# A change to a kernel

A Trainium2 kernel in Tile for eight cores. Each change is traced through the code before it is run; then its result is given, and at the end why.

## The reference

~~~python
import math
import jax, jax.numpy as jnp
from jax import lax
import numpy as np
D_MODEL = 2048
BATCH = 1
SEQ = 256
DEPTH = 1
CHUNK = 64
EPS = 1e-6
MIX_WIDTH = D_MODEL
RET_HEAD_DIM = 128
RET_WIDTH = MIX_WIDTH // 2
RET_HEADS = RET_WIDTH // RET_HEAD_DIM
ROPE_BASE = 10000.0
SWA_HEAD_DIM = 64
SWA_WIDTH = MIX_WIDTH - RET_WIDTH
SWA_HEADS = SWA_WIDTH // SWA_HEAD_DIM
SWA_GQA_RATIO = 8
SWA_KV_HEADS = SWA_HEADS // SWA_GQA_RATIO
SWA_WINDOW = 128
WINDOW_CHUNKS = SWA_WINDOW // CHUNK
RET_COLS = 4 * RET_WIDTH
SWA_Q_COLS = SWA_HEADS * SWA_HEAD_DIM
SWA_KV_COLS = SWA_KV_HEADS * SWA_HEAD_DIM
SWA_COLS = SWA_Q_COLS + 2 * SWA_KV_COLS
IN_COLS = RET_COLS + SWA_COLS
D_FF = ((8 * D_MODEL // 3 + 255) // 256) * 256
CONV_WIDTH = 3
NEG_INF = -1e30
kernel_name = "hybrid_retention_swa_sink_convglu"
def rms_norm(x, g):
    xf = x.astype(jnp.float32)
    y = xf * lax.rsqrt(jnp.mean(xf * xf, axis=-1, keepdims=True) + EPS)
    return (y * g.astype(jnp.float32)).astype(x.dtype)
def rotary(x, pos):
    d = x.shape[-1]
    half = d // 2
    inv_freq = ROPE_BASE ** (-jnp.arange(half, dtype=jnp.float32) / half)
    ang = pos[:, None] * inv_freq[None, :]
    cos = jnp.cos(ang)[None, :, None, :]
    sin = jnp.sin(ang)[None, :, None, :]
    xf = x.astype(jnp.float32)
    x1, x2 = xf[..., :half], xf[..., half:]
    return jnp.concatenate([x1 * cos - x2 * sin, x1 * sin + x2 * cos], axis=-1).astype(x.dtype)
def retention(q, k, v, g, gn_gain):
    B, T, H, d = q.shape
    NC = T // CHUNK
    log_gamma = jnp.log1p(-jnp.exp2(-5.0 - jnp.arange(H, dtype=jnp.float32)))
    idx = jnp.arange(CHUNK, dtype=jnp.float32)
    decay_intra = jnp.exp(log_gamma[:, None, None] * jnp.abs(idx[:, None] - idx[None, :]))
    decay_q = jnp.exp((idx[:, None] + 1.0) * log_gamma[None, :])
    decay_k = jnp.exp((CHUNK - 1.0 - idx)[:, None] * log_gamma[None, :])
    decay_chunk = jnp.exp(CHUNK * log_gamma)
    qc = q.reshape(B, NC, CHUNK, H, d)
    kc = k.reshape(B, NC, CHUNK, H, d)
    vc = v.reshape(B, NC, CHUNK, H, d)
    s = jnp.einsum('bnqhd,bnkhd->bnhqk', qc, kc) * decay_intra[None, None]
    o_intra = jnp.einsum('bnhqk,bnkhe->bnqhe', s, vc)
    def step(S, inp):
        qi, ki, vi = inp
        o = jnp.einsum('bqhd,bhde->bqhe', qi, S) * decay_q[None, :, :, None]
        S = S * decay_chunk[None, :, None, None] + jnp.einsum(
            'bkhd,bkhe->bhde', ki * decay_k[None, :, :, None], vi)
        return S, o
    S0 = jnp.zeros((B, H, d, d), jnp.float32)
    xs = (jnp.moveaxis(qc, 1, 0), jnp.moveaxis(kc, 1, 0), jnp.moveaxis(vc, 1, 0))
    _, o_inter = lax.scan(step, S0, xs)
    o = (o_intra + jnp.moveaxis(o_inter, 0, 1)).astype(jnp.float32).reshape(B, T, H, d)
    mu = jnp.mean(o, axis=-1, keepdims=True)
    var = jnp.mean(jnp.square(o - mu), axis=-1, keepdims=True)
    on = ((o - mu) * lax.rsqrt(var + EPS)).reshape(B, T, H * d) * gn_gain.astype(jnp.float32)
    return (jax.nn.silu(g.astype(jnp.float32)) * on).astype(q.dtype)
def swa_sink_attention(q, k, v, sinks):
    B, T, Hq, d = q.shape
    Hkv = k.shape[2]
    G = Hq // Hkv
    NC = T // CHUNK
    W = WINDOW_CHUNKS
    qc = q.reshape(B, NC, CHUNK, Hkv, G, d)
    kc = k.reshape(B, NC, CHUNK, Hkv, d)
    vc = v.reshape(B, NC, CHUNK, Hkv, d)
    pad = ((0, 0), (W - 1, 0), (0, 0), (0, 0), (0, 0))
    kp = jnp.pad(kc, pad)
    vp = jnp.pad(vc, pad)
    kb = jnp.concatenate([kp[:, j:j + NC] for j in range(W)], axis=2)
    vb = jnp.concatenate([vp[:, j:j + NC] for j in range(W)], axis=2)
    key_chunk = jnp.arange(NC)[:, None] - (W - 1) + (jnp.arange(W * CHUNK) // CHUNK)[None, :]
    valid = key_chunk >= 0
    s = jnp.einsum('bnqhgd,bnkhd->bhgnqk', qc, kb).astype(jnp.float32) * (d ** -0.5)
    s = jnp.where(valid[None, None, None, :, None, :], s, NEG_INF)
    sink = sinks.astype(jnp.float32).reshape(Hkv, G)[None, :, :, None, None, None]
    m = jnp.maximum(jnp.max(s, axis=-1, keepdims=True), sink)
    p = jnp.exp(s - m)
    denom = jnp.sum(p, axis=-1, keepdims=True) + jnp.exp(sink - m)
    pn = (p / denom).astype(v.dtype)
    o = jnp.einsum('bhgnqk,bnkhd->bnqhgd', pn, vb)
    return o.reshape(B, T, Hq * d)
def causal_depthwise_conv(a, w, b):
    F = a.shape[-1]
    y = lax.conv_general_dilated(
        a, w.reshape(CONV_WIDTH, 1, F).astype(a.dtype),
        window_strides=(1,), padding=[(CONV_WIDTH - 1, 0)],
        dimension_numbers=('NWC', 'WIO', 'NWC'), feature_group_count=F)
    return y + b
def setup_float32(seed: int = 0) -> dict:
    key = jax.random.key(0)
    ks = jax.random.split(key, 13)
    f32 = jnp.float32
    nrm = lambda k, shape: jax.random.normal(k, shape, f32)
    return {
        "x": nrm(ks[0], (BATCH, SEQ, D_MODEL)),
        "ln1": 1.0 + 0.02 * nrm(ks[1], (DEPTH, D_MODEL)),
        "w_in": nrm(ks[2], (DEPTH, D_MODEL, IN_COLS)) * D_MODEL ** -0.5,
        "b_swa": 0.02 * nrm(ks[3], (DEPTH, SWA_COLS)),
        "ret_gn": 1.0 + 0.02 * nrm(ks[4], (DEPTH, RET_WIDTH)),
        "sinks": nrm(ks[5], (DEPTH, SWA_HEADS)),
        "w_out": nrm(ks[6], (DEPTH, MIX_WIDTH, D_MODEL)) * MIX_WIDTH ** -0.5,
        "ln2": 1.0 + 0.02 * nrm(ks[7], (DEPTH, D_MODEL)),
        "w_ffn_in": nrm(ks[8], (DEPTH, D_MODEL, 2 * D_FF)) * D_MODEL ** -0.5,
        "conv_w": nrm(ks[9], (DEPTH, CONV_WIDTH, D_FF)) * CONV_WIDTH ** -0.5,
        "conv_b": 0.02 * nrm(ks[10], (DEPTH, D_FF)),
        "w_ffn_out": nrm(ks[11], (DEPTH, D_FF, D_MODEL)) * D_FF ** -0.5,
        "ln_f": 1.0 + 0.02 * nrm(ks[12], (D_MODEL,)),
    }
def reference_float32(x, ln1, w_in, b_swa, ret_gn, sinks, w_out, ln2, w_ffn_in, conv_w, conv_b, w_ffn_out, ln_f):
    B, T, _ = x.shape
    pos = jnp.arange(T, dtype=jnp.float32)
    for l in range(DEPTH):
        h = rms_norm(x, ln1[l])
        p = h @ w_in[l]
        rq, rk, rv, rg = jnp.split(p[..., :RET_COLS], 4, axis=-1)
        sp = p[..., RET_COLS:] + b_swa[l]
        sq = sp[..., :SWA_Q_COLS]
        sk = sp[..., SWA_Q_COLS:SWA_Q_COLS + SWA_KV_COLS]
        sv = sp[..., SWA_Q_COLS + SWA_KV_COLS:]
        rq = rotary(rq.reshape(B, T, RET_HEADS, RET_HEAD_DIM), pos) * (RET_HEAD_DIM ** -0.5)
        rk = rotary(rk.reshape(B, T, RET_HEADS, RET_HEAD_DIM), pos)
        rv = rv.reshape(B, T, RET_HEADS, RET_HEAD_DIM)
        r_out = retention(rq, rk, rv, rg, ret_gn[l])
        s_out = swa_sink_attention(
            sq.reshape(B, T, SWA_HEADS, SWA_HEAD_DIM),
            sk.reshape(B, T, SWA_KV_HEADS, SWA_HEAD_DIM),
            sv.reshape(B, T, SWA_KV_HEADS, SWA_HEAD_DIM),
            sinks[l])
        mix = jnp.concatenate([r_out, s_out.astype(r_out.dtype)], axis=-1)
        x = x + mix @ w_out[l]
        h = rms_norm(x, ln2[l])
        u = h @ w_ffn_in[l]
        a, b = jnp.split(u, 2, axis=-1)
        a = causal_depthwise_conv(a, conv_w[l], conv_b[l])
        x = x + (jax.nn.gelu(a, approximate=False) * b) @ w_ffn_out[l]
    return rms_norm(x, ln_f)
_drawn_inputs = setup_float32
def setup_float32(seed=0):
    import zlib
    import numpy as np
    out = dict(_drawn_inputs(seed))
    spreads = {}
    factors = {'ln1': 2.961,
     'b_swa': 12.85,
     'ret_gn': 6.66,
     'sinks': 64.0,
     'ln2': 10.507,
     'conv_b': 14.99,
     'ln_f': 8.467}
    for name, (base, spread) in spreads.items():
        noise = np.random.default_rng([zlib.crc32(name.encode()), seed]).standard_normal(out[name].shape)
        drawn = base * np.exp(spread * noise) if base else spread * noise
        out[name] = __import__('jax').numpy.asarray(drawn.astype(out[name].dtype))
    for name, factor in factors.items():
        out[name] = (out[name] * factor).astype(out[name].dtype)
    return out
def setup_inputs():
    return {k: jnp.asarray(v).astype(jnp.bfloat16) for k, v in setup_float32(0).items()}
def reference(**inputs):
    out = reference_float32(**{k: v.astype(jnp.float32) for k, v in inputs.items()})
    return jax.tree.map(lambda v: v.astype(jnp.bfloat16), out)
~~~

## The kernel

This version passes the check below. Parts that the changes do not touch are left out, as marked.

~~~python
import contextlib
import ml_dtypes
import numpy as np
import concourse.bass as bass
from concourse import mybir
from concourse.kernels.custom_comms.operand import DstId, remote_transfer
from concourse.libnrt import PhysicalAddress, get_dma_mask_from_physical, logical_to_physical_core_id
ACT = mybir.ActivationFunctionType
ALU = mybir.AluOpType
AXX = mybir.AxisListType.X
BF = mybir.dt.bfloat16
F32 = mybir.dt.float32
R8 = ("core_a", "core_b", "hbm")
C8 = ("hbm", "core_a", "core_b")
EPS = 1e-6
D = 2048
KT = 16
KI = 8
FS = 704
NB = 6
GROUPS = ((0, 128), (128, 64), (192, 64))
def col_block(r):
    return (r % 2) * 4 + r // 2
# ... lines 24 to 37 left out
def _tables():
# ... lines 39 to 56 left out
    NEG = -1e30
# ... lines 58 to 63 left out
def kernel(tc, ins, outs):
# ... lines 65 to 69 left out
    dim_d = nc.inline_tensor(bf(np.concatenate([dec_np, np.tile(im_np, (8, 1))], axis=1)), name="dim_tab")
    x = ins["x"]
    w_in = ins["w_in"]
    POOL = mybir.EngineType.Pool
    SYNC = mybir.DependencyInfo(mybir.DependencyClass.Sync, mybir.DependencyReason.DATA)
    with contextlib.ExitStack() as es:
# ... lines 76 to 78 left out
        cp = es.enter_context(tc.sbuf_pool(name="consts", bufs=1))
        sp = es.enter_context(tc.sbuf_pool(name="acts", bufs=1))
        tp = es.enter_context(tc.sbuf_pool(name="tmp", bufs=2))
        pp = es.enter_context(tc.psum_pool(name="ps", bufs=1))
        def bank(i, shape, dt, name):
            return pp.tile(shape, dt, tag=f"bank{i}", name=name)
        xn = [sp.tile([128, 1024], BF, name=f"xn{h}") for h in range(2)]
        idb_t = cp.tile([128, 128], BF, name="idb")
        idb = idb_t[:]
        vec = cp.tile([8, 128], BF, name="vec")
# ... lines 89 to 92 left out
        pid_sp = nc.sync.partition_id()
        win = wp.tile([128, KI, 6, 256], BF, tag="big", name="win")
        pair = pid_sp // 2
        wsrc = w_in[0, :, 0:5120].rearrange("(k p) (g m c) -> k p g m c", p=128, m=4, c=256)
        for k in range(KI):
            if k % 2 == 0:
                (nc.sync if k else nc.scalar).dma_start(out=win[:, k : k + 2, 5, :], in_=w_in[0, 128 * k : 128 * k + 256, 5120:5376].rearrange("(k p) c -> p k c", p=128))
            nc.sync.dma_start(out=win[:, k, 0:5, :], in_=wsrc[k, :, :, bass.ds(pair, 1), :].rearrange("p g m c -> p (g m) c"))
        queue = []
        def later(dst, src):
            queue.append((dst, src))
        gate = []
        def issue(n):
            for dst, src in queue[:n]:
                d = nc.sync.dma_start(out=dst, in_=src)
                for g in gate:
                    tc.add_manual_dep(d.ins, g.ins.name, SYNC, reason="load after an exchange")
                gate.clear()
            del queue[:n]
        tf = cp.tile([128, 384], F32, name="tf")
        later(tf[:], tf_d[:, :])
        cs = tf[:, 0:256].rearrange("p (h a c) -> p h a c", h=2, a=2)
        idf = tf[:, 256:384]
        dim_t = cp.tile([128, 1028], BF, name="dim")
        dec, im = dim_t[:, 0:256], dim_t[:, 256:1028]
        later(dim_t[:], dim_d[bass.ds(pid_sp * 128, 128), :])
        masks = [im[:, 128:386].rearrange("p (a b) -> p a b", a=2), im[:, 386:772].rearrange("p (a b) -> p a b", a=2)]
        wo = wp.tile([128, KT, 256], BF, name="wo")
        wout = [(wo[:, k0 : k0 + 4, :], ins["w_out"][0, 128 * k0 : 128 * k0 + 512, :].rearrange("(k p) c -> p k c", p=128)) for k0 in range(0, 16, 4)]
        later(*wout[0])
        bsw = cp.tile([128, 256], BF, name="bsw")
        kvh = pid_sp // 4
        later(bsw[:, 0:128], ins["b_swa"][0, bass.ds(pid_sp * 128, 128)].partition_broadcast(128))
        kvb = ins["b_swa"][0, 1024:1280].rearrange("(a c) -> a c", a=2)
        later(bsw[:, 128:256].rearrange("p (a c) -> p a c", a=2), kvb[:, bass.ds(kvh * 64, 64)].partition_broadcast(128))
        snk = cp.tile([128, 2], BF, name="snk")
        later(snk[:], ins["sinks"][0, :].partition_broadcast(128))
        n_tables = len(queue)
        for w in wout[1:]:
            later(*w)
        cvw = cp.tile([4, FS], BF, name="cvw")
        l2r = cp.tile([2, 128], BF, name="l2r")
        gnr = cp.tile([1, 128], BF, name="gnr")
        lnf = cp.tile([128, 256], BF, name="lnf")
        small = [
            (gnr[:], ins["ret_gn"][0:1, :]),
            (cvw[0:3, :], ins["conv_w"][0, :, :]),
            (cvw[3:4, :], ins["conv_b"][0:1, :]),
            (l2r[:], ins["ln2"][0, :].rearrange("(k p) -> k p", p=128)),
            None,
            None,
            (lnf[:], ins["ln_f"][:].partition_broadcast(128)),
        ]
        wf = wp.tile([128, KT, 2, FS], BF, name="wf")
        for c0, c1, n in ((0, 384, 2), (384, 704, 4)):
            for k0 in range(0, 16, n):
                for ab in range(2):
                    src = ins["w_ffn_in"][0, 128 * k0 : 128 * (k0 + n), bass.ds(pid_sp * FS + (5632 * ab + c0), c1 - c0)]
                    later(wf[:, k0 : k0 + n, ab, c0:c1], src.rearrange("(k p) c -> p k c", p=128))
        first = queue[n_tables + 3 :]
        del queue[n_tables + 3 :]
        queue.extend(d or first.pop(0) for d in small)
        queue.extend(first)
        wz = cp.tile([128, 512], BF, name="wz")
        nc.vector.memset(wz[:], 0.0)
        def warm(ps, n):
            for _ in range(n):
                nc.tensor.matmul(ps, lhsT=wz[:, 0:128], rhs=wz[:, 0 : ps.shape[1]], start=True, stop=True)
        warm(bank(5, [128, 512], F32, "warm0")[:], 4)
        vt0 = cp.tile([128, 8], F32, name="vt0")
        def rsqrt_into(out, ms):
            return nc.gpsimd.tensor_tensor(out=out, in0=ms, in1=nhalf[:, 0 : ms.shape[1]], op=ALU.pow)
        ssqr = sp.tile([128, 2], F32, name="ssqr")
        prec = [sp.tile([128, 768], BF, name=f"prec{h}") for h in range(2)]
        mixall = [sp.tile([128, 8, 2, 128], BF, name=f"mixall{h}") for h in range(2)]
        hall = [sp.tile([128, 8, 2, 128], BF, name=f"hall{h}") for h in range(2)]
        sqall = [sp.tile([128, 8], F32, name=f"sqall{h}") for h in range(2)]
        gall = [[sp.tile([128, 8, 2, 128], BF, name=f"gall{h}{i}") for i in range(3)] for h in range(2)]
        fin = [sp.tile([128, 8, 256], BF, name=f"fin{h}") for h in range(2)]
        finq = [sp.tile([128, 24], F32, name=f"finq{h}") for h in range(2)]
        shared = [ssqr, *prec, *mixall, *hall, *sqall, *gall[0], *gall[1], *fin, *finq]
        cc = es.enter_context(tc.collective(replica_groups=[list(range(8))], shared_outs=[t[:] for t in shared], sems=17))
        def core_of(arm, rank):
            node = arm.logical - arm.logical % 8
            pa = PhysicalAddress.from_phys(logical_to_physical_core_id(node + rank, 0, trn_type="TRN2"))
            return pa, get_dma_mask_from_physical(arm.pa.phys, pa.phys)
        def to_partner(*sends):
            for arm in tc.SwitchCoreId([POOL], n=128):
                pa, mask = core_of(arm, arm.logical % 8 ^ 1)
                nq = bin(mask).count("1")
                for dst, src, sem in sends:
                    cc.remote_dma_fused(
                        [remote_transfer(dst_ids=[DstId(rid=pa.rid, pnc=pa.pnc)], dma_engine_mask=mask, remote_sem=cc.sems[sem].sem, src=src, dst=dst)]
                    )
            for dst, src, sem in sends:
                cc.wait_inc(cc.sems[sem], nq, acquire=[dst])
        def allgather(dst, src, sem):
            n = cc.remote_dma_broadcast_einops(dst, src, remote_sem=cc.sems[sem], repeat="R p f -> S p R f")
            cc.wait_inc(cc.sems[sem], n, acquire=[dst])
        ssq = sp.tile([128, 2], F32, name="ssq")
        xT = []
        for h in range(2):
            junk = tp.tile([128, 1024], BF, tag="junk", bufs=1, name=f"junk{h}")
            nc.scalar.activation(junk[:], xn[h][:], ACT.Square, accum_out=ssq[:, h : h + 1])
            t = sp.tile([128, KI, 128], BF, name=f"xT{h}")
            for q in range(0, KI, 4):
                ps = bank((7, 6, 5, 7)[2 * h + q // 4], [128, 4, 128], BF, f"xtp{h}{q}")
                for k in range(q, q + 4):
                    nc.tensor.transpose(ps[:, k - q, :], xn[h][:, 128 * k : 128 * k + 128], idb)
                if h == 0 and q == 0:
                    vps = bank(2, [128, 8], BF, "vps")
                    nc.tensor.transpose(vps[:], vec[:], idb[0:8, 0:8])
                    nc.vector.tensor_copy(vt0[:], vps[:])
                nc.vector.tensor_tensor(out=t[:, q : q + 4], in0=ps[:], in1=vt0[:, q : q + 4].unsqueeze(2).to_broadcast([128, 4, 128]), op=ALU.mult)
            xT.append(t)
        to_partner((ssqr[:], ssq[:], 12))
        for h in range(2):
            nc.vector.memset(fin[h][:], 0.0)
            nc.vector.memset(finq[h][:], 0.0)
        ones_b = cp.tile([128, 1], BF, name="ones_b")
        nc.vector.memset(ones_b[:], 1.0)
        ones_f = cp.tile([128, 128], F32, name="ones_f")
        nc.vector.memset(ones_f[:], 1.0)
        nhalf = cp.tile([128, 2], F32, name="nhalf")
        nc.vector.memset(nhalf[:], -0.5)
        ss1 = sp.tile([128, 2], F32, name="ss1")
        nc.vector.tensor_tensor(out=ss1[:], in0=ssq[:], in1=ssqr[:], op=ALU.add)
        ms1 = sp.tile([128, 2], F32, name="ms1")
        nc.vector.tensor_scalar(out=ms1[:], in0=ss1[:], scalar1=1.0 / D, scalar2=EPS, op0=ALU.mult, op1=ALU.add)
        rsq1 = sp.tile([128, 2], F32, name="rsq1")
        rsqrt_into(rsq1[:], ms1[:])
        rsq1h = sp.tile([128, 2], F32, name="rsq1h")
        nc.vector.tensor_scalar(out=rsq1h[:], in0=rsq1[:], scalar1=0.5, scalar2=None, op0=ALU.mult)
        rs1 = [rsq1[:, h : h + 1] for h in range(2)]
        rs1h = [rsq1h[:, h : h + 1] for h in range(2)]
        csr = []
        issue(n_tables)
        def rope_table(h):
            c = sp.tile([128, 2, 64], F32, name=f"csr{h}")
            nc.vector.tensor_scalar(out=c[:], in0=cs[:, h], scalar1=rs1[h], scalar2=None, op0=ALU.mult)
            csr.append(c)
        own = (pid_e % 2) * 128
        oth = 128 - own
        kvc = (pid_e // 4) * 64
        P1, P2, PO = [], [], []
        for h in range(2):
            PO.append(bank(3 * h, [128, 4, 128], F32, f"PO_{h}"))
            P2.append(bank(3 * h + 1, [128, 512], F32, f"P2_{h}"))
            P1.append(bank(3 * h + 2, [128, 4, 128], F32, f"P1_{h}"))
        def project(h, k):
            st, sk = k == 0, dict(skip_group_check=True)
            lt = xT[h][:, k, :]
            last = k == KI - 1
            nc.tensor.matmul(PO[h][:], lhsT=lt, rhs=win[:, k, 0:4, bass.ds(oth, 128)], start=st, stop=last)
            nc.tensor.matmul(P2[h][:, 256:384], lhsT=lt, rhs=win[:, k, 4, bass.ds(oth, 128)], start=st, stop=last, **sk)
            kv = win[:, k, 5, :].rearrange("p (a c) -> p a c", a=2)
            nc.tensor.matmul(P2[h][:, 128:256], lhsT=lt, rhs=kv[:, :, bass.ds(kvc, 64)], start=False, stop=False, **sk)
            nc.tensor.matmul(P2[h][:, 0:128], lhsT=lt, rhs=win[:, k, 4, bass.ds(own, 128)], start=False, stop=False, **sk)
        def project_own(h, k):
            nc.tensor.matmul(P1[h][:], lhsT=xT[h][:, k, :], rhs=win[:, k, 0:4, bass.ds(own, 128)], start=k == 0, stop=False, skip_group_check=True)
        psend = []
        def send(h):
            t = sp.tile([128, 768], BF, name=f"psend{h}")
            gate.append(nc.scalar.copy(t[:, 0:512], PO[h][:].rearrange("p g c -> p (g c)")))
            nc.vector.tensor_copy(t[:, 512:768], P2[h][:, 128:384])
            psend.append(t)
            if h:
                to_partner(*((prec[i][:], psend[i][:], 13 + i) for i in range(2)))
        def accumulate_swa(h):
            sk = dict(skip_group_check=True)
            nc.tensor.matmul(P2[h][:, 0:128], lhsT=idb, rhs=prec[h][:, 640:768], start=False, stop=False, **sk)
            nc.tensor.matmul(P2[h][:, 128:256], lhsT=idb, rhs=prec[h][:, 512:640], start=False, stop=True, **sk)
        def accumulate_ret(h):
            nc.tensor.matmul(P1[h][:].rearrange("p g c -> p (g c)"), lhsT=idb, rhs=prec[h][:, 0:512], start=False, stop=True, skip_group_check=True)
        vN, kT_r, kT_s, sw = [], [], [], []
        mixT = [sp.tile([128, 2, 128], BF, name=f"mixT{h}") for h in range(2)]
        p_sb = [sp.tile([128, 2, 130 + 128 * h], BF, name=f"p_sb{h}") for h in range(2)]
        nc.vector.memset(p_sb[1][:], 0.0)
        qzs = [sp.tile([128, 2, 128], BF, name=f"qz{h}") for h in range(2)]
# ... lines 272 to 274 left out
        def retention(h):
            P = P1[h][:].rearrange("p g c -> p (g c)")
            qk = P[:, 0:256].rearrange("p (a b c) -> p (a b) c", a=2, b=2)
            A = tp.tile([128, 2, 2, 64], F32, tag="rA", name=f"rA{h}")
            B = tp.tile([128, 2, 2, 64], F32, tag="rB", name=f"rB{h}")
            f4 = lambda t: t[:].rearrange("p a b c -> p (a b) c")
            nc.vector.tensor_tensor(out=f4(A), in0=qk, in1=csr[h][:, 0, :].unsqueeze(1).to_broadcast([128, 4, 64]), op=ALU.mult)
            yield "1"
            nc.vector.tensor_tensor(out=f4(B), in0=qk, in1=csr[h][:, 1, :].unsqueeze(1).to_broadcast([128, 4, 64]), op=ALU.mult)
            yield "1b"
            rot = tp.tile([128, 2, 2, 64], BF, tag="rot", name=f"rot{h}")
# ... lines 286 to 288 left out
            v = sp.tile([128, 128], BF, name=f"vN{h}")
            nc.scalar.activation(v[:], P[:, 256:384], ACT.Copy, scale=rs1[h])
            vN.append(v)
            th = tp.tile([128, 128], F32, tag="th", name=f"th{h}")
            tg = tp.tile([128, 128], F32, tag="tg", name=f"tg{h}")
# ... lines 294 to 299 left out
            qkT = sp.tile([128, 2, 128], BF, name=f"qkT{h}")
# ... lines 301 to 303 left out
            sg = tp.tile([128, 128], F32, tag="sg", name=f"sg{h}")
# ... lines 305 to 310 left out
            pt = tp.tile([128, 2, 128], BF, tag="rpt", name=f"rpt{h}")
# ... lines 312 to 318 left out
            st = tp.tile([128, 6], F32, tag="bnst", name=f"bnst{h}")
            nc.vector.bn_stats(st[:], ops[:])
            yield "8"
            mv = tp.tile([128, 2], F32, tag="bnmv", name=f"bnmv{h}")
            nc.vector.bn_aggr(mv[:], st[:])
            ve = tp.tile([128, 1], F32, tag="bnve", name=f"bnve{h}")
            nc.gpsimd.tensor_scalar(out=ve[:], in0=mv[:, 1:2], scalar1=EPS, scalar2=None, op0=ALU.add)
            rg = tp.tile([128, 1], F32, tag="bnrg", name=f"bnrg{h}")
            rsqrt_into(rg[:], ve[:])
            yield "8b"
            oc = tp.tile([128, 128], F32, tag="oc", name=f"oc{h}")
            nc.vector.scalar_tensor_tensor(out=oc[:], in0=ops[:], scalar=mv[:, 0:1], in1=sg[:], op0=ALU.subtract, op1=ALU.mult)
            yield "9"
            ro = tp.tile([128, 128], BF, tag="ro", name=f"rout{h}")
            nc.scalar.activation(ro[:], oc[:], ACT.Copy, scale=rg[:])
            yield "10"
            tp2 = bank((7, 2)[h], [128, 128], BF, f"rot2{h}")
            nc.tensor.transpose(tp2[:], ro[:], idb)
            gate.append(nc.scalar.activation(mixT[h][:, 0, :], tp2[:], ACT.Copy, scale=vt[:, 26:27]))
            yield "11"
        def swa(h):
            P = P2[h]
            s = sp.tile([128, 5, 64], BF, name=f"sw{h}")
            sv = s[:].rearrange("p a b -> p (a b)")
            nc.vector.scalar_tensor_tensor(out=sv[:, 192:320], in0=P[:, 128:256], scalar=rs1[h], in1=bsw[:, 128:256], op0=ALU.mult, op1=ALU.add)
            nc.vector.scalar_tensor_tensor(out=sv[:, 0:128], in0=P[:, 0:128], scalar=rs1[h], in1=bsw[:, 0:128], op0=ALU.mult, op1=ALU.add)
            nc.vector.tensor_copy(sv[:, 128:192], sv[:, 192:256])
            sw.append(s)
            yield "1"
            tps = bank((0, 3)[h], [128, 2, 128], BF, f"stp{h}")
            nc.tensor.transpose(tps[:, 0, :], sv[:, 0:128], idb)
            tk = bank((7, 0)[h], [128, 128], BF, f"stk{h}")
            nc.tensor.transpose(tk[:], sv[:, 128:256], idb)
            yield "2"
            kk = sp.tile([128, 128], BF, name=f"skT{h}")
# ... lines 354 to 359 left out
            nk = 128 + 64 * h
            sps = bank((1, 4)[h], [128, 2, 256], F32, f"ss{h}")
            for hd in range(2):
                nc.tensor.matmul(sps[:, hd, 0 : nk + 1], lhsT=im[:, 0:128], rhs=masks[h][:, hd, :], start=True, stop=False, skip_group_check=True)
                if h:
                    nc.tensor.matmul(sps[:, hd, 0:64], lhsT=qz[:, hd, :], rhs=kT_s[0][:, 64:128], start=False, stop=False, skip_group_check=True)
                nc.tensor.matmul(sps[:, hd, nk - 128 : nk], lhsT=qz[:, hd, :], rhs=kk[:], start=False, stop=True, skip_group_check=True)
            yield "4"
            m0 = tp.tile([128, 2], F32, tag="m0", name=f"m0{h}")
            nc.vector.reduce_max(m0[:], sps[:, :, 0 : nk + 1], axis=AXX)
            nm = tp.tile([128, 2], F32, tag="nm", name=f"nm{h}")
            nc.vector.tensor_scalar(out=nm[:], in0=m0[:], scalar1=-0.125, scalar2=None, op0=ALU.mult)
            yield "5"
            den = tp.tile([128, 2], F32, tag="den", name=f"den{h}")
# ... lines 374 to 379 left out
            pT = tp.tile([128, 2, nb, 128], BF, tag="pT", name=f"pT{h}")
# ... lines 381 to 384 left out
            rd = tp.tile([128, 2], F32, tag="rd", name=f"rd{h}")
# ... lines 386 to 393 left out
            so = tp.tile([128, 2, 64], BF, tag="so", name=f"sout{h}")
# ... lines 395 to 400 left out
        def mix_exchange(h):
            if h:
                nc.scalar.activation(gel[:], wz[:, 0:1], ACT.Gelu)
            allgather(mixall[h][:].rearrange("p r a b -> p r (a b)"), mixT[h][:].rearrange("p a b -> p (a b)"), h)
        gel = cp.tile([128, 1], F32, name="gel")
        xcol = (pid_e // 2) * 256
        x1l = [sp.tile([128, 2, 128], BF, name=f"x1l{h}") for h in range(2)]
        x1b = [sp.tile([128, 2, 128], BF, name=f"x1b{h}") for h in range(2)]
        x1n = [sp.tile([128, 256], BF, name=f"x1n{h}") for h in range(2)]
        op = []
        def out_proj_part(h, q):
            ps = op[h]
            cb = q // 4
            if q % 4 == 0:
                nc.tensor.matmul(ps[:, cb, :], lhsT=xn[h][:, bass.ds(xcol + 128 * cb, 128)], rhs=idb, start=True, stop=False)
            for r in range(2 * (q % 4), 2 * (q % 4) + 2):
                for j in range(2):
                    nc.tensor.matmul(ps[:, cb, :], lhsT=wo[:, 8 * j + r, 128 * cb : 128 * cb + 128], rhs=mixall[h][:, r, j, :], start=False, stop=(r == 7 and j == 1))
        def out_proj(h):
# ... lines 420 to 428 left out
            sq = tp.tile([128, 2, 128], BF, tag="x1sq", name=f"x1sq{h}")
# ... lines 430 to 432 left out
        def x1_stats(h, sq):
            qs = bank((6, 0)[h], [128, 1], F32, f"qs{h}")
            for cb in range(2):
                nc.tensor.matmul(qs[:], lhsT=sq[:, cb, :], rhs=ones_b[:], start=cb == 0, stop=cb == 1)
            qf = tp.tile([128, 1], F32, tag="qf", name=f"qf{h}")
            gate.append(nc.vector.tensor_copy(qf[:], qs[:]))
            n = cc.remote_dma_broadcast_einops(sqall[h][:].unsqueeze(2), qf[:], remote_sem=cc.sems[4 + h], repeat="R p f -> S p R f")
            cc.wait_inc(cc.sems[4 + h], n, acquire=[sqall[h][:]])
        def x1_natural(h):
            xt = bank((6, 0)[h], [128, 2, 128], BF, f"x1t{h}")
            for cb in range(2):
                nc.tensor.transpose(xt[:, cb, :], x1b[h][:, cb, :], idb)
            nc.vector.tensor_copy(x1n[h][:], xt[:].rearrange("p a b -> p (a b)"))
        vt = cp.tile([128, 27], F32, name="vt")
        nc.vector.memset(vt[:], 0.0)
        def channel_columns():
            vp2 = bank(7, [128, 27], BF, "vp2")
            nc.tensor.transpose(vp2[:, 26:27], gnr[:], idb[0:1, 0:1])
            nc.tensor.transpose(vp2[:, 0:2], l2r[:], idb[0:2, 0:2])
            for b in range(NB):
                w = 128 if b < 5 else 64
                nc.tensor.transpose(vp2[0:w, 2 + 4 * b : 6 + 4 * b], cvw[:, 128 * b : 128 * b + w], idb[0:4, 0:4])
            nc.scalar.copy(vt[:, 0:22], vp2[:, 0:22])
            nc.scalar.copy(vt[0:64, 22:26], vp2[0:64, 22:26])
            nc.scalar.copy(vt[:, 26:27], vp2[:, 26:27])
        chains = dict(r=retention(0), s=swa(0), R=retention(1), S=swa(1))
        order = (
            "a0 p0 b0 a1 b1 p1 a2 b2 p2 a3 b3 p3 a4 b4 a5 b5 a6 b6 a7 send0 b7 send1 p4 p5 p6 p7 q0 q1 +s ++ s1 r1 r1b r1c q2 q3 s2 q4 *s s3 r2 q5 s4 S1 q6 r3 q7 ** "
            "s5 r5 r6 S2 w4x5 s6 R1 r7 r8 S3 s7 r8b R1b v S4 s8 g r9 s9 w2x3 s10 R1c R2 r10 w2x4 s11 r11 0 R3 S5 w2x4 R5 R6 G S6 w6x6 R7 R8 R8b S7 w6x4 S8 R9 S9 A S10 R10 R11 S11 1 "
            "B C D E F I H o"
        )
        for step in order.split():
            k = int(step[-1]) if step[-1].isdigit() else -1
            if step[0] == "w":
                i, n = map(int, step[1:].split("x"))
                warm(bank(i, [128, 128], F32, f"warm{i}")[:], n)
            elif step == "send0":
                send(0)
            elif step == "send1":
                send(1)
                issue(3 + 5 + 7)
                rope_table(0)
                rope_table(1)
                for h in range(2):
                    nk = 128 + 64 * h
                    nc.vector.tensor_scalar(out=masks[h][0:2, :, nk], in0=snk[0:2, :], scalar1=8.0, scalar2=None, op0=ALU.mult)
            elif step[0] in "ab":
                project("ab".index(step[0]), k)
            elif step[0] in "pq":
                project_own("pq".index(step[0]), k)
            elif step[0] in "+*":
                (accumulate_swa if step[1] == "s" else accumulate_ret)("+*".index(step[0]))
            elif step in "01":
                mix_exchange(int(step))
                issue(4 - 4 * int(step))
                if step == "0":
                    op.append(bank(7, [128, 2, 128], F32, "op0"))
            elif step in "gG":
                gates["gG".index(step)]()
            elif step == "v":
                channel_columns()
            elif step == "o":
                sq0 = out_proj(0)
                issue(5)
            elif step in "ABCDEFIH":
                out_proj_part(0, "ABCDEFIH".index(step))
            else:
                assert next(chains[step[0]]) == step[1:], step
        wu = wp.tile([128, 8, 5, 256], BF, tag="big", name="wu")
        wuh = wp.tile([128, 4, 256], BF, name="wuh")
        for b in range(5):
            src = ins["w_ffn_out"][0, :, :].rearrange("(r f) c -> f r c", f=FS)
            later(wu[:, :, b, :], src[128 * b : 128 * b + 128])
        for q in range(2):
            src = ins["w_ffn_out"][0, :, :].rearrange("(m q f) c -> q f m c", q=2, f=FS)
            later(wuh[64 * q : 64 * q + 64], src[q, 640:704])
        sq1 = out_proj(1)
        wl = wp.tile([128, KT, 2, 64], BF, name="wl")
        rs2b, dgs = [], []
        def norm2(h):
            ss = tp.tile([128, 1], F32, tag="ss2", name=f"ss2{h}")
            nc.vector.reduce_sum(ss[:], sqall[h][:], axis=AXX)
            ms = tp.tile([128, 1], F32, tag="ms2", name=f"ms2{h}")
            nc.vector.tensor_scalar(out=ms[:], in0=ss[:], scalar1=1.0 / D, scalar2=EPS, op0=ALU.mult, op1=ALU.add)
            r = tp.tile([128, 1], F32, tag="r2", name=f"r2{h}")
            rsqrt_into(r[:], ms[:])
            dg = tp.tile([128, 128], F32, tag="dg", name=f"dg{h}")
            nc.vector.tensor_scalar(out=dg[:], in0=idf, scalar1=r[:], scalar2=None, op0=ALU.mult)
            dgs.append(dg)
        def norm2_rows(h):
            ps = bank((6, 0)[h], [128, 128], F32, f"rsb{h}")
            nc.tensor.matmul(ps[:], lhsT=ones_f[:], rhs=dgs[h][:], start=True, stop=True)
            b = sp.tile([128, 128], F32, name=f"rs2b{h}")
            nc.vector.tensor_copy(b[:], ps[:])
            rs2b.append(b)
        gT = [sp.tile([128, NB, 128], BF, name=f"gT{h}") for h in range(2)]
        aS = [sp.tile([128, NB, 130], BF, name=f"aS{h}") for h in range(2)]
# ... lines 530 to 562 left out
        def ffn_gate(h, b, ps, pa, pbb):
            w = 128 if b < 5 else 64
            a = aS[h]
            bs = tp.tile([128, 128], BF, tag="bs", bufs=4, name=f"bs{h}{b}")
            y = tp.tile([128, 128], F32, tag="cy", bufs=3, name=f"cy{h}{b}")
            y1 = tp.tile([128, 128], F32, tag="cy1", bufs=3, name=f"cy1{h}{b}")
            y2 = tp.tile([128, 128], F32, tag="cy2", bufs=3, name=f"cy2{h}{b}")
            ge = tp.tile([128, 128], BF, tag="ge", bufs=4, name=f"ge{h}{b}")
# ... lines 571 to 576 left out
            def taps():
                nc.vector.scalar_tensor_tensor(out=y1[0:w, :], in0=a[0:w, b, 1:129], scalar=cw(1), in1=y[0:w, :], op0=ALU.mult, op1=ALU.add)
                nc.vector.scalar_tensor_tensor(out=y2[0:w, :], in0=a[0:w, b, 2:130], scalar=cw(2), in1=y1[0:w, :], op0=ALU.mult, op1=ALU.add)
                nc.scalar.activation(ge[0:w, :], y2[0:w, :], ACT.Gelu)
            def product():
                nc.vector.tensor_tensor(out=gT[h][0:w, b, :], in0=ge[0:w, :], in1=bs[0:w, :], op=ALU.mult)
                if b % 2:
                    i = b // 2
                    allgather(gall[h][i][:].rearrange("p r a b -> p r (a b)"), gT[h][:, b - 1 : b + 1, :].rearrange("p a b -> p (a b)"), [6, 7, 8][i] + 3 * h)
# ... lines 586 to 588 left out
        def advance():
            for stages in pending[::-1]:
                stages.pop(0)()
            pending[:] = [p for p in pending if p]
        gh = [sp.tile([128, 4, 128], BF, name=f"gh{h}") for h in range(2)]
        def ffn_out(h):
            g5 = gall[h][2][0:64, :, 1, :].rearrange("p (m q) t -> p m q t", q=2)
            nc.vector.tensor_copy(gh[h][0:64], g5[:, :, 0, :])
            nc.vector.tensor_copy(gh[h][64:128], g5[:, :, 1, :])
            ps = [bank(((7, 6, 2), (1, 0, 3))[h][c], [128, w], F32, f"y{h}{c}") for c, (_, w) in enumerate(GROUPS)]
            cs_ = [slice(c0, c0 + w) for c0, w in GROUPS]
            for c in range(3):
                nc.tensor.matmul(ps[c][:], lhsT=idb, rhs=x1n[h][:, cs_[c]], start=True, stop=False)
            for b in range(4):
                for r in range(8):
                    for c in range(3):
                        nc.tensor.matmul(ps[c][:], lhsT=gall[h][b // 2][:, r, b % 2, :], rhs=wu[:, r, b, cs_[c]], start=False, stop=False)
            for c in range(3):
                for r in range(8):
                    nc.tensor.matmul(ps[c][:], lhsT=gall[h][2][:, r, 0, :], rhs=wu[:, r, 4, cs_[c]], start=False, stop=False)
                for m in range(4):
                    nc.tensor.matmul(ps[c][:], lhsT=gh[h][:, m, :], rhs=wuh[:, m, cs_[c]], start=False, stop=m == 3)
            return ps
        def fin_incs():
            total = 0
            for r in range(8):
                src_pa, dst_pa = (PhysicalAddress.from_phys(logical_to_physical_core_id(q, 0, trn_type="TRN2")) for q in (r, 0))
                total += bin(get_dma_mask_from_physical(src_pa.phys, dst_pa.phys)).count("1")
            return 2 * total
        def ffn_send(h, ps):
            z = sp.tile([128, 256], BF, name=f"z{h}")
            zs = sp.tile([128, 3], F32, name=f"zs{h}")
            jk = tp.tile([128, 256], BF, tag="jk", name=f"jk{h}")
            for c, (c0, w) in enumerate(GROUPS):
                cols = slice(c0, c0 + w)
                last = nc.vector.tensor_tensor(out=z[:, cols], in0=ps[c][:], in1=lnf[:, cols], op=ALU.mult)
                nc.scalar.activation(jk[:, cols], ps[c][:], ACT.Square, accum_out=zs[:, c : c + 1])
            for arm in tc.SwitchCoreId([POOL], n=128):
                me = arm.logical % 8
                pa, mask = core_of(arm, 0)
                sem = cc.sems[15 + h].sem
                for src, dst in ((z[:], fin[h][:, col_block(me), :]), (zs[:], finq[h][:, 3 * me : 3 * me + 3])):
                    cc.remote_dma_fused([remote_transfer(dst_ids=[DstId(rid=pa.rid, pnc=pa.pnc)], dma_engine_mask=mask, remote_sem=sem, src=src, dst=dst)])
                if not me:
                    cc.wait_inc(cc.sems[15 + h], fin_incs(), acquire=[fin[h][:], finq[h][:]])
            return last
        def final(h):
            zj = tp.tile([128, 24], F32, tag="zj", name=f"zj{h}")
            zm = tp.tile([128, 1], F32, tag="zm", name=f"zm{h}")
            nc.vector.tensor_tensor_reduce(out=zj[:], in0=finq[h][:], in1=ones_f[:, 0:24], scale=1.0 / D, scalar=EPS, op0=ALU.mult, op1=ALU.add, accum_out=zm[:])
            zr = tp.tile([128, 1], F32, tag="zr", name=f"zr{h}")
            rsqrt_into(zr[:], zm[:])
            yo = sp.tile([128, D], BF, name=f"yo{h}")
            f = fin[h][:].rearrange("p r c -> p (r c)")
            nc.scalar.activation(yo[:, 1536:2048], f[:, 1536:2048], ACT.Copy, scale=zr[:])
            nc.vector.tensor_scalar(out=yo[:, 0:512], in0=f[:, 0:512], scalar1=zr[:], scalar2=None, op0=ALU.mult)
            nc.vector.tensor_scalar(out=yo[:, 512:1536], in0=f[:, 512:1536], scalar1=zr[:], scalar2=None, op0=ALU.mult)
            return yo
        def store(h, yo):
            rows = outs[0][0, 128 * h : 128 * h + 128, :]
            a = [eng.dma_start(out=rows[:, c0:c1], in_=yo[:, c0:c1]) for eng, c0, c1 in ((nc.sync, 0, 512), (nc.scalar, 1536, 2048), (nc.sync, 512, 1536))]
            return a
        done = ffn_in_first(3)
        norm2(0)
# ... lines 653 to 676 left out
        for d in d0:
            tc.add_manual_dep(d.ins, last.ins.name, SYNC, reason="after the last exchange is ready")
        store(1, final(1))
~~~

## The check

Each version is built for the chip and then run in the instruction-level simulator with its race detector on. The run must end, and the outputs must be finite and agree with the reference within bounds. A version can fail by a data race, a semaphore race, a deadlock, NaN or inf, wrong values, a read of memory that it has not written, or a refusal by the build. The simulator fills memory that was never written with NaN and refuses most reads of bytes that still belong to an earlier tile. Tile gives a tile its slot at its first write; tiles of one tag take their slots in the order in which the code first writes them, while other ready work may be reordered; a deadlock over slots is found when the kernel is built.

## Change 1, to the kernel above

~~~diff
--- before.py
+++ after.py
@@ -120,11 +120,11 @@
         wo = wp.tile([128, KT, 256], BF, name="wo")
         wout = [(wo[:, k0 : k0 + 4, :], ins["w_out"][0, 128 * k0 : 128 * k0 + 512, :].rearrange("(k p) c -> p k c", p=128)) for k0 in range(0, 16, 4)]
         later(*wout[0])
-        bsw = cp.tile([128, 256], BF, name="bsw")
+        bsw = cp.tile([2, 256], BF, name="bsw")
         kvh = pid_sp // 4
-        later(bsw[:, 0:128], ins["b_swa"][0, bass.ds(pid_sp * 128, 128)].partition_broadcast(128))
+        later(bsw[:, 0:128], ins["b_swa"][0, bass.ds(pid_sp * 128, 128)].partition_broadcast(2))
         kvb = ins["b_swa"][0, 1024:1280].rearrange("(a c) -> a c", a=2)
-        later(bsw[:, 128:256].rearrange("p (a c) -> p a c", a=2), kvb[:, bass.ds(kvh * 64, 64)].partition_broadcast(128))
+        later(bsw[:, 128:256].rearrange("p (a c) -> p a c", a=2), kvb[:, bass.ds(kvh * 64, 64)].partition_broadcast(2))
         snk = cp.tile([128, 2], BF, name="snk")
         later(snk[:], ins["sinks"][0, :].partition_broadcast(128))
         n_tables = len(queue)
@@ -168,9 +168,8 @@
         hall = [sp.tile([128, 8, 2, 128], BF, name=f"hall{h}") for h in range(2)]
         sqall = [sp.tile([128, 8], F32, name=f"sqall{h}") for h in range(2)]
         gall = [[sp.tile([128, 8, 2, 128], BF, name=f"gall{h}{i}") for i in range(3)] for h in range(2)]
-        fin = [sp.tile([128, 8, 256], BF, name=f"fin{h}") for h in range(2)]
-        finq = [sp.tile([128, 24], F32, name=f"finq{h}") for h in range(2)]
-        shared = [ssqr, *prec, *mixall, *hall, *sqall, *gall[0], *gall[1], *fin, *finq]
+        fin = [sp.tile([128, 8, 132], F32, name=f"fin{h}") for h in range(2)]
+        shared = [ssqr, *prec, *mixall, *hall, *sqall, *gall[0], *gall[1], *fin]
         cc = es.enter_context(tc.collective(replica_groups=[list(range(8))], shared_outs=[t[:] for t in shared], sems=17))
         def core_of(arm, rank):
             node = arm.logical - arm.logical % 8
@@ -192,8 +191,7 @@
         ssq = sp.tile([128, 2], F32, name="ssq")
         xT = []
         for h in range(2):
-            junk = tp.tile([128, 1024], BF, tag="junk", bufs=1, name=f"junk{h}")
-            nc.scalar.activation(junk[:], xn[h][:], ACT.Square, accum_out=ssq[:, h : h + 1])
+            nc.scalar.activation(fin[h][:, 0:4, 0:128].bitcast(BF), xn[h][:].rearrange("p (a b) -> p a b", a=4), ACT.Square, accum_out=ssq[:, h : h + 1])
             t = sp.tile([128, KI, 128], BF, name=f"xT{h}")
             for q in range(0, KI, 4):
                 ps = bank((7, 6, 5, 7)[2 * h + q // 4], [128, 4, 128], BF, f"xtp{h}{q}")
@@ -208,7 +206,6 @@
         to_partner((ssqr[:], ssq[:], 12))
         for h in range(2):
             nc.vector.memset(fin[h][:], 0.0)
-            nc.vector.memset(finq[h][:], 0.0)
         ones_b = cp.tile([128, 1], BF, name="ones_b")
         nc.vector.memset(ones_b[:], 1.0)
         ones_f = cp.tile([128, 128], F32, name="ones_f")
@@ -225,6 +222,18 @@
         nc.vector.tensor_scalar(out=rsq1h[:], in0=rsq1[:], scalar1=0.5, scalar2=None, op0=ALU.mult)
         rs1 = [rsq1[:, h : h + 1] for h in range(2)]
         rs1h = [rsq1h[:, h : h + 1] for h in range(2)]
+        rinv = sp.tile([128, 2], F32, name="rinv")
+        nc.vector.tensor_tensor(out=rinv[:], in0=ms1[:], in1=rsq1[:], op=ALU.mult)
+        rhl = sp.tile([128, 2, 2], BF, name="rhl")
+        nc.vector.tensor_copy(rhl[:, :, 0], rinv[:])
+        nc.vector.tensor_tensor(out=rhl[:, :, 1], in0=rinv[:], in1=rhl[:, :, 0], op=ALU.subtract)
+        rrow = [sp.tile([2, 128], BF, name=f"rrow{h}") for h in range(2)]
+        def scale_rows():
+            ps = bank(6, [2, 2, 128], BF, "rrow")
+            for h in range(2):
+                nc.tensor.transpose(ps[:, h, :], rhl[:, h, :], idb)
+            for h in range(2):
+                nc.vector.tensor_copy(rrow[h][:], ps[:, h, :])
         csr = []
         issue(n_tables)
         def rope_table(h):
@@ -260,6 +269,7 @@
                 to_partner(*((prec[i][:], psend[i][:], 13 + i) for i in range(2)))
         def accumulate_swa(h):
             sk = dict(skip_group_check=True)
+            nc.tensor.matmul(P2[h][:, 0:256], lhsT=rrow[h][:], rhs=bsw[:], start=False, stop=False, **sk)
             nc.tensor.matmul(P2[h][:, 0:128], lhsT=idb, rhs=prec[h][:, 640:768], start=False, stop=False, **sk)
             nc.tensor.matmul(P2[h][:, 128:256], lhsT=idb, rhs=prec[h][:, 512:640], start=False, stop=True, **sk)
         def accumulate_ret(h):
@@ -340,9 +350,9 @@
             P = P2[h]
             s = sp.tile([128, 5, 64], BF, name=f"sw{h}")
             sv = s[:].rearrange("p a b -> p (a b)")
-            nc.vector.scalar_tensor_tensor(out=sv[:, 192:320], in0=P[:, 128:256], scalar=rs1[h], in1=bsw[:, 128:256], op0=ALU.mult, op1=ALU.add)
-            nc.vector.scalar_tensor_tensor(out=sv[:, 0:128], in0=P[:, 0:128], scalar=rs1[h], in1=bsw[:, 0:128], op0=ALU.mult, op1=ALU.add)
-            nc.vector.tensor_copy(sv[:, 128:192], sv[:, 192:256])
+            nc.scalar.activation(s[:, 2:4, :], P[:, 128:192].unsqueeze(1).to_broadcast([128, 2, 64]), ACT.Copy, scale=rs1[h])
+            nc.scalar.activation(sv[:, 0:128], P[:, 0:128], ACT.Copy, scale=rs1[h])
+            nc.scalar.activation(s[:, 4, :], P[:, 192:256], ACT.Copy, scale=rs1[h])
             sw.append(s)
             yield "1"
             tps = bank((0, 3)[h], [128, 2, 128], BF, f"stp{h}")
@@ -457,8 +467,8 @@
             nc.scalar.copy(vt[:, 26:27], vp2[:, 26:27])
         chains = dict(r=retention(0), s=swa(0), R=retention(1), S=swa(1))
         order = (
-            "a0 p0 b0 a1 b1 p1 a2 b2 p2 a3 b3 p3 a4 b4 a5 b5 a6 b6 a7 send0 b7 send1 p4 p5 p6 p7 q0 q1 +s ++ s1 r1 r1b r1c q2 q3 s2 q4 *s s3 r2 q5 s4 S1 q6 r3 q7 ** "
-            "s5 r5 r6 S2 w4x5 s6 R1 r7 r8 S3 s7 r8b R1b v S4 s8 g r9 s9 w2x3 s10 R1c R2 r10 w2x4 s11 r11 0 R3 S5 w2x4 R5 R6 G S6 w6x6 R7 R8 R8b S7 w6x4 S8 R9 S9 A S10 R10 R11 S11 1 "
+            "a0 p0 b0 a1 b1 p1 a2 b2 p2 a3 b3 p3 a4 b4 a5 b5 p4 a6 b6 t a7 send0 b7 send1 p5 p6 p7 q0 q1 +s ++ s1 r1 r1b r1c q2 q3 s2 s3 q4 *s r2 q5 s4 S1 r3 q6 q7 ** "
+            "s5 r5 r6 S2 w4x5 s6 R1 r7 r8 S3 s7 r8b R1b v S4 s8 g r9 s9 w2x3 s10 R1c R2 r10 w2x4 s11 r11 0 R3 S5 w2x4 R5 R6 G S6 w6x6 R7 R8 R8b S7 w6x4 S8 R9 S9 A S10 R10 S11 R11 1 "
             "B C D E F I H o"
         )
         for step in order.split():
@@ -489,6 +499,8 @@
                     op.append(bank(7, [128, 2, 128], F32, "op0"))
             elif step in "gG":
                 gates["gG".index(step)]()
+            elif step == "t":
+                scale_rows()
             elif step == "v":
                 channel_columns()
             elif step == "o":
@@ -614,10 +626,12 @@
             for r in range(8):
                 src_pa, dst_pa = (PhysicalAddress.from_phys(logical_to_physical_core_id(q, 0, trn_type="TRN2")) for q in (r, 0))
                 total += bin(get_dma_mask_from_physical(src_pa.phys, dst_pa.phys)).count("1")
-            return 2 * total
+            return total
         def ffn_send(h, ps):
-            z = sp.tile([128, 256], BF, name=f"z{h}")
-            zs = sp.tile([128, 3], F32, name=f"zs{h}")
+            zf = sp.tile([128, 132], F32, name=f"z{h}")
+            z = zf[:, 0:128].bitcast(BF)
+            zs = zf[:, 128:132]
+            nc.vector.memset(zs, 0.0)
             jk = tp.tile([128, 256], BF, tag="jk", name=f"jk{h}")
             for c, (c0, w) in enumerate(GROUPS):
                 cols = slice(c0, c0 + w)
@@ -627,22 +641,27 @@
                 me = arm.logical % 8
                 pa, mask = core_of(arm, 0)
                 sem = cc.sems[15 + h].sem
-                for src, dst in ((z[:], fin[h][:, col_block(me), :]), (zs[:], finq[h][:, 3 * me : 3 * me + 3])):
-                    cc.remote_dma_fused([remote_transfer(dst_ids=[DstId(rid=pa.rid, pnc=pa.pnc)], dma_engine_mask=mask, remote_sem=sem, src=src, dst=dst)])
+                dst = fin[h][:, me, :]
+                cc.remote_dma_fused([remote_transfer(dst_ids=[DstId(rid=pa.rid, pnc=pa.pnc)], dma_engine_mask=mask, remote_sem=sem, src=zf[:], dst=dst)])
                 if not me:
-                    cc.wait_inc(cc.sems[15 + h], fin_incs(), acquire=[fin[h][:], finq[h][:]])
+                    cc.wait_inc(cc.sems[15 + h], fin_incs(), acquire=[fin[h][:]])
             return last
         def final(h):
-            zj = tp.tile([128, 24], F32, tag="zj", name=f"zj{h}")
+            zj = tp.tile([128, 32], F32, tag="zj", name=f"zj{h}")
             zm = tp.tile([128, 1], F32, tag="zm", name=f"zm{h}")
-            nc.vector.tensor_tensor_reduce(out=zj[:], in0=finq[h][:], in1=ones_f[:, 0:24], scale=1.0 / D, scalar=EPS, op0=ALU.mult, op1=ALU.add, accum_out=zm[:])
+            nc.vector.tensor_tensor_reduce(
+                out=zj[:].rearrange("p (r c) -> p r c", r=8), in0=fin[h][:, :, 128:132], in1=ones_f[:, 0:32].rearrange("p (r c) -> p r c", r=8),
+                scale=1.0 / D, scalar=EPS, op0=ALU.mult, op1=ALU.add, accum_out=zm[:],
+            )
             zr = tp.tile([128, 1], F32, tag="zr", name=f"zr{h}")
             rsqrt_into(zr[:], zm[:])
             yo = sp.tile([128, D], BF, name=f"yo{h}")
-            f = fin[h][:].rearrange("p r c -> p (r c)")
-            nc.scalar.activation(yo[:, 1536:2048], f[:, 1536:2048], ACT.Copy, scale=zr[:])
-            nc.vector.tensor_scalar(out=yo[:, 0:512], in0=f[:, 0:512], scalar1=zr[:], scalar2=None, op0=ALU.mult)
-            nc.vector.tensor_scalar(out=yo[:, 512:1536], in0=f[:, 512:1536], scalar1=zr[:], scalar2=None, op0=ALU.mult)
+            by_col = sorted(range(8), key=col_block)
+            out = lambda r: yo[:, 256 * col_block(r) : 256 * col_block(r) + 256]
+            for r in by_col[6:]:
+                nc.scalar.activation(out(r), fin[h][:, r, 0:128].bitcast(BF), ACT.Copy, scale=zr[:])
+            for r in by_col[:6]:
+                nc.vector.tensor_scalar(out=out(r), in0=fin[h][:, r, 0:128].bitcast(BF), scalar1=zr[:], scalar2=None, op0=ALU.mult)
             return yo
         def store(h, yo):
             rows = outs[0][0, 128 * h : 128 * h + 128, :]
~~~

### Trace

1. The hunks, in order:
 - `bsw` shrinks to [2, 256], and both its DMAs broadcast to 2 partitions.
 - `fin` becomes F32 [128, 8, 132]; `finq` leaves, also from `shared`.
 - `junk` leaves; Square writes into a BF view of `fin[h]`. The `finq` memset leaves.
 - `rinv`, `rhl`, `rrow` and `scale_rows` (bank 6) are new.
 - `accumulate_swa` gains a K=2 matmul into `P2[h][:, 0:256]`.
 - `swa` step 1 becomes three ScalarE activations.
 - `order` gains `t` and moves p4, s3, q6/r3 and S11/R11; the dispatcher gains `t`.
 - `fin_incs` is halved. `ffn_send` packs `zf` [128, 132] and sends once to row `me`.
 - `final` reads sums from columns 128:132 and data by rank.

2. Bias load. `later(bsw[:, 0:128], ...partition_broadcast(2))` fills both rows with the 128 query biases, and the second DMA fills columns 128:192 with k and 192:256 with v. The queue still holds six entries at `n_tables = len(queue)`: tf, dim, wout[0], two for bsw, snk. The later slice `n_tables + 3` is therefore unmoved. All printed readers of `bsw` are in the new matmul; the hidden parts of `swa` cannot be checked for others.

3. Square into `fin`. `fin[h][:, 0:4, 0:128]` has row step 132 F32 words and 128 contiguous words; as BF that is [128, 4, 256] with step 264. The input `xn[h]` is viewed as [128, 4, 256], so the counts match at 1024. Does the scratch survive into the result? `nc.vector.memset(fin[h][:], 0.0)` comes later in code and covers all 1056 words. It overlaps the Square output, so Tile orders ScalarE before VectorE. The accumulator adds along the free dimension, so splitting it 4 by 256 leaves the sum alone.

4. Could a peer's late write into `fin` on core 0 meet that memset or Square? A peer sends only in `ffn_send`, after its gathers needed data from core 0. That data left core 0 through VectorE and ScalarE work queued behind the early memset. The memset is still the last local write before the exchange, and the Square precedes it by dependency. The added access has an ordered path.

5. Scale rows. `rinv = ms1 * rsq1` is sqrt(ms). For `rhl[:, :, 0]` the copy rounds to BF; `rhl[:, :, 1]` holds the F32 difference, rounded. All are SBUF operands on VectorE, with `rsq1` from GpSimd ordered by the tile. Together hi and lo carry about 16 bits.

6. `scale_rows`: the stationary operand `rhl[:, h, :]` is [128, 2] and the identity is [128, 128], giving [2, 128] in BF, matching `ps[:, h, :]`. The Trainium skill's PSUM page says a transpose of 2-byte elements writes aligned pairs; each run is 128 elements, starting at byte 0 or 256, so every element lands in place. Both rows are fully written before the two copies read them.

7. Bank 6. Earlier holder: index 2*0+4//4 = 1 of (7, 6, 5, 7), so `xtp04`, read by the VectorE multiply. Projection tiles hold banks 0, 1, 2 and 3, 4, 5. The printed users of bank 6 after it (`qs0`, `x1t0`, `warm6`, `rsb0`) are all later in code, as are the chain steps. The rrow tile is released after two copies at `t`. No cycle is formed there.

8. Does `t` stall TensorE in a loop across cores? It needs `ssqr`, which the partner sends in `to_partner((ssqr[:], ssq[:], 12))`. That send needs the partner's Squares of `xn`, with no projection involved. The partner reaches it independently of this core's `t`, so the wait ends.

9. Bias matmul. lhsT `rrow[h]` is [2, 128], rhs `bsw` [2, 256], both BF from partition 0; output [128, 256] F32 in one bank. Row p, column c gains (hi + lo)[p] * b[c]. Step a0 or b0 opened the bank with `start=st` on columns 256:384, then columns 0:256 were written and their bits set, so `start=False` adds. Is the bias sent to the partner and counted twice? `send(h)` copies `P2[h][:, 128:384]` at send0 or send1, before `+s` and `*s`, and Tile serializes that read against the later write. It is counted once, and multiplying by `rs1[h]` gives back b.

10. Columns. `prec[h][:, 640:768]` goes to 0:128 and 512:640 to 128:256, unchanged. In `swa`, `s[:, 2:4, :]` gets k (128:192) twice through a zero step, `sv[:, 0:128]` gets q, `s[:, 4, :]` gets v (192:256). The old code put k at 128:192 and 192:256 and v at 256:320: identical layout. ScalarE may read PSUM, the outputs are SBUF, and the [128, 1] scale is the form `vN` uses. Reuse of bank 1 or 4 by `sps` follows these reads.

11. Order string. For p: 0, 1, 2, 3, 4, then 5, 6, 7, each once. For q: 0 to 7 each once, with `**` after q7. For s: 1, 2, 3, 4 in sequence, with `*s` before S1 and `+s` before s1. For r: r1, r1b, r1c, r2, r3, r5, as before, so the yield assertion holds as the old order did. S11 and R11 both still precede `1`. R11 allocates bank 2, writes and reads it inside one step; the body of S11 is left out. The token `t` is in none of "ab", "pq", "+*", "01", "gG", so it reaches its branch.

12. `ffn_send`. `z` is [128, 256] BF over words 0:128, and `zs` is words 128:132. For c = 0, 1, 2 the columns 0:128, 128:192 and 192:256 fill `z`, and accumulators fill 128, 129, 130; word 131 keeps the memset zero. All 132 words are thus written before `src=zf[:]`. Could pairs of BF read as F32 look like NaN? The exponent comes from the odd element, which is a finite BF, so the word is finite.

13. Semaphore 15 + h. Each of eight ranks now issues one transfer, raising it by its mask's popcount; `fin_incs` returns the sum over r = 0..7 once. Previously two transfers met `2 * total`. The wait needs every increment, so no subset meets it, and the removed `finq` took its acquire entry with it.

14. `final`. The sum runs over fin[:, :, 128:132], 8 by 4 = 32 entries, eight of them zero, against `ones_f[:, 0:32]`; 24 real sums remain. On cores other than 0, `fin` is zeros and `zm` is EPS. `by_col` is [0, 2, 4, 6, 1, 3, 5, 7]: ranks 5 and 7 go to blocks 6 and 7 (1536:2048) on ScalarE, the other six to 0:1536 on VectorE. That agrees with the slices in `store`, and row `me` maps back through `col_block(r)`.

15. Space: `fin` plus `finq` goes from 4192 to 4224 bytes, and `junk` frees 2048 per partition; the new tiles are a few hundred bytes. SBUF shrinks overall.

16. Weighing. No fault was found in values, counts or ordering. The riskiest new access is the scratch Square inside a shared receive buffer, closed by the full `nc.vector.memset(fin[h][:], 0.0)` ahead of every exchange into it. The remaining doubt is builder acceptance of the strided bitcasts and the 3-D reduce. The forecast is a pass.

Verdict before the run: it passes the check (chance of passing: 84 in 100).

### Result

The version passed the check.

## Why change 1 passed

A near version produced NaN or inf:

~~~text
concourse.bass_interp.WorkerFailure: Worker process crashed during simulation: 1 (exit code 1), 2 (exit code 1), 4 (exit code 1), 6 (exit code 1), 7 (exit code 1), 8 (exit code 1)
Worker 1 raised bass_rust.NonfiniteError: z0_1956 has 2 nan elements, 0.005918560606060606%
(The other workers' errors are in this exception's `raised`, and on stderr.)
~~~

From that version to this one (the hunks that bear on the fault; 3 others are left out):

~~~diff
--- before.py
+++ after.py
@@ -169,5 +169,5 @@
         sqall = [sp.tile([128, 8], F32, name=f"sqall{h}") for h in range(2)]
         gall = [[sp.tile([128, 8, 2, 128], BF, name=f"gall{h}{i}") for i in range(3)] for h in range(2)]
-        fin = [sp.tile([128, 8, 264], BF, name=f"fin{h}") for h in range(2)]
+        fin = [sp.tile([128, 8, 132], F32, name=f"fin{h}") for h in range(2)]
         shared = [ssqr, *prec, *mixall, *hall, *sqall, *gall[0], *gall[1], *fin]
         cc = es.enter_context(tc.collective(replica_groups=[list(range(8))], shared_outs=[t[:] for t in shared], sems=17))
@@ -629,7 +629,8 @@
             return total
         def ffn_send(h, ps):
-            z = sp.tile([128, 264], BF, name=f"z{h}")
-            zs = z[:, 256:264].bitcast(F32)
-            nc.vector.memset(z[:, 256:264], 0.0)
+            zf = sp.tile([128, 132], F32, name=f"z{h}")
+            z = zf[:, 0:128].bitcast(BF)
+            zs = zf[:, 128:132]
+            nc.vector.memset(zs, 0.0)
             jk = tp.tile([128, 256], BF, tag="jk", name=f"jk{h}")
             for c, (c0, w) in enumerate(GROUPS):
@@ -642,5 +643,5 @@
                 sem = cc.sems[15 + h].sem
                 dst = fin[h][:, me, :]
-                cc.remote_dma_fused([remote_transfer(dst_ids=[DstId(rid=pa.rid, pnc=pa.pnc)], dma_engine_mask=mask, remote_sem=sem, src=z[:], dst=dst)])
+                cc.remote_dma_fused([remote_transfer(dst_ids=[DstId(rid=pa.rid, pnc=pa.pnc)], dma_engine_mask=mask, remote_sem=sem, src=zf[:], dst=dst)])
                 if not me:
                     cc.wait_inc(cc.sems[15 + h], fin_incs(), acquire=[fin[h][:]])
~~~

The fragile place is the packed send buffer in `ffn_send`, where BF16 products and F32 square sums share one tile and one transfer. The near version declared it `z = sp.tile([128, 264], BF, ...)` and wrote the sums through `zs = z[:, 256:264].bitcast(F32)`. Its message reports 2 NaN elements at 0.005918560606060606%, which is 2 of 33792 = 128 × 264. So the whole of `z0` was judged as BF16. Read that way, the low half of a finite F32 sum is an arbitrary 16-bit pattern, and two of those had an all-ones exponent with a nonzero fraction, which is NaN.

The reader was likely the transfer with `src=z[:]`; the message does not name the instruction.

The passing version declares `zf = sp.tile([128, 132], F32, ...)` and bitcasts the product part to BF instead. Each product pair, seen as F32, takes its exponent from the odd (high) BF16 element, which is finite, so the word is finite; the sums are seen as what they are. `fin` is declared F32 [128, 8, 132] to match.

The deciding rule, that finiteness is tested in the dtype of the access, comes from the message's element count and this diff, not from the Trainium skill. The bytes sent are sound either way.

On a chip. No chip run of this version is shown, and a pass in the simulator leaves that open.

The trace in hindsight. The forecast was right. Step 12 decided it: it asked how the BF pairs look as F32 and closed on the odd element's exponent. That is the risk the near version met in the opposite direction. Step 16 nevertheless ranked the scratch Square as the riskiest access.

Step 7 is false in "The printed users of bank 6 after it (`qs0`, `x1t0`, `warm6`, `rsb0`)": `ffn_out(0)` also takes bank 6 for `y01`, from `(7, 6, 2)`. It comes later as well.

Step 11 left the body of S11 open because it is not printed. Step 4 rested on a guess that the scheduler keeps the memset ahead of the later work. The pass settles step 16's doubt about the strided bitcasts and the 3-D reduce.

To carry over. When a change packs two dtypes into one tile for a single transfer, check each part's bit patterns in the dtype in which the transfer reads it: F32 words seen as BF16 can show NaN in their low halves, while finite BF16 pairs seen as F32 stay finite.
